# A change to a kernel

A Trainium2 kernel in Tile for eight cores. Each change is traced through the code before it is run; then its result is given, and at the end why.

## The inputs

From the reference program:

~~~python
D_MODEL = 1024
BATCH = 1
SEQ = 512
DEPTH = 1
NSA_HEADS = 8
NSA_KV_GROUPS = 2
NSA_REP = NSA_HEADS // NSA_KV_GROUPS
NSA_HEAD_DIM = 64
CMP_LEN = 32
CMP_STRIDE = 16
SLC_LEN = 64
SLC_TOPK = 8
WIN_LEN = 512
Q_BLK = 128
SEL_Q_BLK = 64
FORCE_SCORE = 1.0e4
NEG = -1.0e30
GDN_HEADS = 4
GDN_HEAD_DIM = 128
GDN_CONV = 4
GDN_CHUNK = 64
FFN_DIM = 2816
FFN_CONV = 3
DEEPNORM_ALPHA = (2.0 * DEPTH) ** 0.25
DEEPNORM_BETA = (8.0 * DEPTH) ** -0.25
LN_EPS = 1e-5
RMS_EPS = 1e-6
NSA_Q_W = NSA_HEADS * NSA_HEAD_DIM
NSA_KV_W = NSA_KV_GROUPS * NSA_HEAD_DIM
GDN_W = GDN_HEADS * GDN_HEAD_DIM
IN_WIDTHS = (NSA_Q_W, NSA_KV_W, NSA_KV_W, NSA_KV_W, NSA_KV_W, NSA_KV_W, NSA_KV_W,
             3 * NSA_HEADS, 3 * GDN_W, GDN_HEADS, GDN_HEADS, GDN_W, 2 * D_MODEL)
IN_WIDTH = sum(IN_WIDTHS)
kernel_name = "nsa_gdn_gated_hybrid_deepnorm"
~~~

The reference program's inputs, by name, type and shape, before any split over the cores:

~~~text
x: bfloat16 [1, 512, 1024]
w_in: bfloat16 [1, 1024, 5408]
nsa_cmp_pos: bfloat16 [1, 2, 32, 64]
nsa_cmp_w1: bfloat16 [1, 2, 2048, 64]
nsa_cmp_w2: bfloat16 [1, 2, 64, 64]
w_nsa_out: bfloat16 [1, 512, 1024]
gdn_conv_w: bfloat16 [1, 4, 1536]
gdn_a_log: bfloat16 [1, 4]
gdn_dt_bias: bfloat16 [1, 4]
gdn_norm_w: bfloat16 [1, 128]
w_gdn_out: bfloat16 [1, 512, 1024]
w_o: bfloat16 [1, 1024, 1024]
ln1_g: bfloat16 [1, 1024]
ln1_b: bfloat16 [1, 1024]
ffn_w_up: bfloat16 [1, 1024, 5632]
ffn_conv_w: bfloat16 [1, 3, 5632]
ffn_w_down: bfloat16 [1, 2816, 1024]
ln2_g: bfloat16 [1, 1024]
ln2_b: bfloat16 [1, 1024]
~~~

## The kernel

This version passes the check below. Parts that the changes do not touch are left out, as marked.

~~~python
import ml_dtypes
import numpy as np
import concourse.bass as bass
from concourse import mybir
BF = mybir.dt.bfloat16
F32 = mybir.dt.float32
AL = mybir.AluOpType
AF = mybir.ActivationFunctionType
AX = mybir.AxisListType.X
RG = [list(range(8))]
NEG = -1.0e30
ALPHA = 2.0 ** 0.25
LN_EPS = 1e-5
RMS_EPS = 1e-6
O_Q, O_CK, O_CV, O_SK, O_SV, O_WK, O_WV = 0, 512, 640, 768, 896, 1024, 1152
O_G, O_GQ, O_GK, O_GV, O_B, O_D, O_GG, O_M = 1280, 1304, 1816, 2328, 2840, 2844, 2848, 3360
def input_shard_spec():
    return {}
def _constants():
    i = np.arange(128)
    p, f = i[:, None], i[None, :]
    eye = (p == f).astype(np.float32)
# ... lines 23 to 43 left out
    def krows(pos):
        lo = pos % 256
        return np.stack([lo, pos - lo, np.ones_like(pos), np.ones_like(pos)])
# ... lines 47 to 53 left out
def kernel(tc, ins, outs):
    nc = tc.nc
    out = outs[0]
    V, S, G, T = nc.vector, nc.scalar, nc.gpsimd, nc.tensor
# ... lines 58 to 63 left out
    ds = bass.ds
    x = ins["x"][0]
    w_in = ins["w_in"][0].rearrange("(t p) d -> p t d", p=128)
# ... lines 67 to 71 left out
    ):
        pool = [sb0]
        def st(shape, dt, name, bufs=None, tag=None):
            if tag:
                return pool[-1].tile(shape, dt, name=name, tag=tag, bufs=bufs)
            return pool[-1].tile(shape, dt, name=name)
        def ps(shape=(128, 512), dt=F32):
            cnt[0] += 1
            return pp.tile(list(shape), dt, name=f"ps{cnt[0]}", tag="ps")
        def ld(dst, src):
            return nc.sync.dma_start(out=dst, in_=src)
        def lg(dst, src):
            return nc.gpsimd.dma_start(out=dst, in_=src)
        def act_set(name):
            tc.keep_in_program_order(S.preload_act_table_set(name))
        def gated(inst, gate):
            tc.add_manual_dep(inst.ins if hasattr(inst, "ins") else inst, gate.ins.name if hasattr(gate, "ins") else gate.name,
                              mybir.DependencyInfo(mybir.DependencyClass.Sync, mybir.DependencyReason.DATA),
                              reason="hold until the gate has run")
        def act_set_after(name, gate):
            gated(S.preload_act_table_set(name), gate)
        cb = st([128, cb_np.shape[1]], BF, "cb")
        wO1 = st([128, 8, 1024], BF, "wO1")
        wO = st([128, 8, 1024], BF, "wO")
        wU = st([128, 8, 704], BF, "wU")
        wD = st([128, 8, 3, 1024], BF, "wD")
        lnp = st([128, 4, 512], BF, "lnp")
        xres = st([128, 512], BF, "xres")
        cJ = st([128, 128], F32, "cJ")
# ... lines 101 to 103 left out
        eps_ln = st([128, 1], F32, "eps_ln")
        oT = st([128, 8, 2, 64], BF, "oT")
        oR = st([128, 8, 2, 64], BF, "oR")
        gT = st([128, 8, 3, 64], BF, "gT")
        gR = st([128, 8, 3, 64], BF, "gR")
        early = tc.sbuf_pool(name="sb1", bufs=1)
        pool.append(early.__enter__())
        xn = st([128, 4, 1024], BF, "xn")
# ... lines 112 to 120 left out
        hd = nc.sync.snap(pid % 4)
# ... lines 122 to 126 left out
        cI, cOne, cMU, cML, cMN, cMT, cB32, cO64, cO128 = (cb[:, 128 * j:128 * (j + 1)] for j in range(9))
        cMC = cb[:, 1152:1276]
        cTri = cb[:, 1276:1404]
        cSL = cb[:, 1404:1532]
        V.memset(eps_ln[:], LN_EPS)
        wz = st([128, 512], BF, "wz")
        V.memset(wz[:], 0.0)
        def warm(n, gate=None, cols=512):
            p = ps()
            for _ in range(n):
                w_ = T.matmul(p[:, 0:cols], lhsT=wz[:, 0:128], rhs=wz[:, 0:cols], start=True, stop=True)
                if gate is not None:
                    gated(w_, gate)
        warm(9)
        def fl(t):
            return t[:].rearrange("p n s -> p (n s)")
        xT = st([128, 8, 512], BF, "xT")
        def transpose_x():
            for k in range(8):
                p = ps((128, 512), BF)
                for t in range(4):
                    T.transpose(p[:, 128 * t:128 * t + 128], xn[:, t, 128 * k:128 * k + 128], cI)
                if k % 2 or k == 6:
                    last = V.tensor_copy(xT[:, k, :], p[:])
                else:
                    S.copy(xT[:, k, :], p[:])
            return last
        def projT(w, c0, m):
            p = ps()
            for k in range(8):
                T.matmul(p[0:m, :], lhsT=w[:, k, c0:c0 + m], rhs=xT[:, k, :], start=k == 0, stop=k == 7)
            return p
# ... lines 159 to 161 left out
        wd_v = ins["ffn_w_down"][0].rearrange("(r c) d -> c r d", c=352)
        def load_down(m, gate):
            n = 128 if m < 2 else 96
            for r in (0, 4):
                d = ld(wD[0:n, r:r + 4, m, :], wd_v[128 * m:128 * m + n, r:r + 4, :])
                gated(d, gate)
        def shared_loads():
            small = []
            for i in range(2):
                small.append((xres[64 * i:64 * i + 64, :], x[ds(pid * 64, 64), 512 * i:512 * i + 512]))
            small.append((cJ[:], cf_d[:, 384:512]))
            for m in range(3):
                n = 128 if m < 2 else 96
                for b in range(2):
                    c = 6 * m + 3 * b
                    small.append((cvf[c:c + 3, 0:n], fcw[:, ds(2816 * b + pid * 352 + m * 128, n)]))
            for j, nme in enumerate(("ln1_g", "ln1_b", "ln2_g", "ln2_b")):
                for i in range(2):
                    small.append((lnp[64 * i:64 * i + 64, j, :], ins[nme][0:1, 512 * i:512 * i + 512].to_broadcast([64, 512])))
            big = []
            for i, nme in enumerate(("w_nsa_out", "w_gdn_out")):
                big.append((wO1[:, 4 * i:4 * i + 4, :], ins[nme][0].rearrange("(r p) d -> p r d", p=128)))
            for k in range(0, 8, 4):
                big.append((wO[:, k:k + 4, :], wo_v[:, k:k + 4, :]))
            for i in range(2):
                big.append((wU[:, :, 352 * i:352 * i + 352], wu_v[:, :, ds(2816 * i + pid * 352, 352)]))
            for r in (0, 4):
                big.append((wD[:, r:r + 4, 0, :], wd_v[0:128, r:r + 4, :]))
            for j, (d_, s_) in enumerate(big):
                ld(d_, s_)
                if 0 < j:
                    for d2, s2 in small[4 * j - 4:4 * j]:
                        ld(d2, s2)
        V.memset(cvf[:], 0.0)
        def nsa_arm():
# ... lines 197 to 214 left out
            for i in range(2):
                ld(w1[64 * i:64 * i + 64, :, 64 * i:64 * i + 64],
                   ins["nsa_cmp_w1"][0, i].rearrange("(l d) o -> d l o", d=64))
            wM = st([128, 8, 512], BF, "wM")
            ld(wM[:, :, 0:256], w_in[:, :, ds(O_M + p4 * 256, 256)])
            ld(wM[:, :, 256:384], w_in[:, :, ds(O_M + 1024 + p4 * 256, 128)])
            ld(wM[:, :, 384:512], w_in[:, :, ds(O_GG + p4 * 128, 128)])
            shared_loads()
            qTs = [st([68, 512], BF, f"qT{h}") for h in range(2)]
            ksT = st([68, 512], BF, "ksT")
# ... lines 225 to 250 left out
            OFF = {0: (0, 0), 1: (0, 128), 2: (1, 0), 3: (2, 0)}
            pn = {}
            def scores(h, b):
                sp = [ps((128, w)) for w in (384, 384, 512)]
                P = st([128, 1280], BF, f"P{h}{b}")
                base = 0
                for q in range(4):
                    ti, o = OFF[q]
                    w = 128 * (q + 1)
                    pt = sp[ti]
                    T.matmul(pt[:, o:o + w], lhsT=qTs[h][:, 128 * q:128 * q + 128], rhs=kTs[b][:, 0:w], start=True, stop=False)
                    T.matmul(pt[:, o + w - 128:o + w], lhsT=cI, rhs=cMU, start=False, stop=True)
                    V.tensor_reduce(nm[:, h, b, q:q + 1], pt[:, o:o + w], AX, AL.max, negate=True)
                    S.activation(P[:, base:base + w], pt[:, o:o + w], AF.Exp, bias=nm[:, h, b, q:q + 1], accum_out=den[:, h, b, q:q + 1])
                    pn[h, b, q] = P[:, base:base + w]
                    base += w
            def norm(h, b):
                V.reciprocal(den[:, h, b, :], den[:, h, b, :])
                V.tensor_tensor(den[:, h, b, :], den[:, h, b, :], sgt[:, :, 8 * ((b + 1) % 3) + h], AL.mult)
                for q in range(4):
                    V.tensor_scalar(dgm[:, h, b, 128 * q:128 * q + 128], cI, den[:, h, b, q:q + 1], None, AL.mult)
            def flip(h, b):
                tp = [ps((128, 512)), ps((128, 512)), ps((128, 256))]
                pos = ((0, 0), (1, 0), (2, 0), (1, 384))
                for k in range(4):
                    ti, o = pos[k]
                    for q in range(k, 4):
                        T.matmul(tp[ti][:, o + 128 * (q - k):o + 128 * (q - k) + 128], lhsT=pn[h, b, q][:, 128 * k:128 * k + 128],
                                 rhs=dgm[:, h, b, 128 * q:128 * q + 128], start=True, stop=True)
                e = st([128, 1280], BF, f"e{h}{b}")
                S.copy(e[:, 0:512], tp[0][:])
                V.tensor_copy(e[:, 512:1024], tp[1][:])
                S.copy(e[:, 1024:1280], tp[2][:])
                return [e[:, o_:o_ + w_] for o_, w_ in ((0, 512), (512, 384), (1024, 256), (896, 128))]
            def weigh(h, b, e, first):
                for k in range(4):
                    T.matmul(otp[64 * h:64 * h + 64, 128 * k:512], lhsT=vex[:, k, b, :], rhs=e[k],
                             start=first and k == 0, stop=False)
            def merge(b, c, eng):
                p = projT(wM, 256 * b + 128 * c, 128)
                S.activation(gT[:, :, 2 * b + c, :], p[:].rearrange("p (s t) -> p s t", s=8), AF.Tanh, scale=0.5)
            scores(0, 0)
            vex = st([128, 4, 2, 64], BF, "vex")
            graw = st([128, 4, 18], F32, "graw")
# ... lines 295 to 337 left out
            norm(1, 0)
            scores(1, 1)
            weigh(0, 1, e, False)
            merge(0, 0, S)
            kcp = ps((64, 31))
            T.matmul(kcp[:], lhsT=w2[0:64, :], rhs=hg[0:64, :], start=True, stop=True)
            V.tensor_scalar(kcT[0:64, :], kcp[:], 0.5, None, AL.mult)
# ... lines 345 to 363 left out
                norm(h, 2)
                Pc.append(pc)
            weigh(1, 0, e, True)
            merge(0, 1, S)
            e = flip(1, 1)
            merge(1, 0, S)
            nwp = ps((128, 1), BF)
            T.transpose(nwp[:], nwr[:], cI[0:1, 0:1])
            nwc = st([128, 1], F32, "nwc")
            V.tensor_scalar(nwc[:], nwp[:], 0.5, None, AL.mult)
            p = projT(wM, 384, 128)
            th = st([128, 512], BF, "th")
            S.activation(th[:], p[:], AF.Tanh, scale=0.5)
            V.tensor_scalar(th[:], th[:], 1.0, nwc[:, 0:1], AL.add, AL.mult)
# ... lines 378 to 387 left out
                Pc[h] = ec
            weigh(1, 1, e, False)
            for h in range(2):
                T.matmul(otp[64 * h:64 * h + 64, :], lhsT=vce[:], rhs=Pc[h][:], start=False, stop=True)
            V.tensor_copy(oT[:, :, 0, :], otp[:].rearrange("p (s t) -> p s t", s=8))
        def gdn_arm():
            hd = nc.sync.snap(pid % 4)
            hg_ = nc.gpsimd.snap(pid % 4)
            act_set("silu_and_others")
            xlast = transpose_x()
            wG = st([128, 8, 256], BF, "wG")
            wM = st([128, 8, 128], BF, "wM")
            for j, o in ((1, O_GQ), (2, O_GV)):
                ld(wG[:, :, 128 * j - 128:128 * j], w_in[:, :, ds(o + hd * 128, 128)])
            ld(wM[:], w_in[:, :, ds(O_M + 1152 + hd * 256, 128)])
            lg(cb[:, 128:], cb_d[:, 128:])
            al2 = st([128, 2], BF, "al2")
            lg(al2[:, 0:1], ins["gdn_a_log"][0:1, ds(hg_, 1)].to_broadcast([128, 1]))
# ... lines 406 to 418 left out
            def diag_taps(j, eng):
                cwc = eng.tensor_copy(cw[:, 4 * j:4 * j + 4], cwb[:, 4 * j:4 * j + 4])
                if eng is V:
                    gated(cwc, xlast)
                for i in range(4 * j, 4 * j + 4):
                    eng.tensor_scalar(dg[:, i, :], cI, cw[:, i:i + 1], None, AL.mult)
            G.memset(gT[:, :, 1:3, :], 0.0)
            G.memset(oT[:, :, 1, :], 0.0)
            hqs = [st([128, 515], BF, f"hq{j}") for j in range(3)]
            for j in range(3):
                V.memset(hqs[j][:, 0:3], 0.0)
            def proj(j):
                p = ps()
                w, c0 = (wG, 128 * j - 128) if j else (wA, 0)
                for k in range(8):
                    T.matmul(p[:], lhsT=w[:, k, c0:c0 + 128], rhs=xT[:, k, :], start=k == 0, stop=k == 7)
                    if k == 5:
                        yield
                S.copy(hqs[j][:, 3:515], p[:])
                yield
            def conv(j):
                p2 = ps()
                for i in range(4):
                    T.matmul(p2[:], lhsT=dg[:, 4 * j + i, :], rhs=hqs[j][:, i:i + 512], start=i == 0, stop=i == 3)
                return p2
# ... lines 444 to 482 left out
            slh = st([128, 2, 4, 128], BF, "slh")
            for n in range(4):
                V.tensor_scalar(slh[:, 0, n, :], cSL, ghf[:, 0, n:n + 1], None, AL.mult)
            beta = st([128, 4], F32, "beta")
            V.tensor_scalar(beta[:], gth[:], 0.5, 0.5, AL.mult, AL.add)
            nbeta = st([128, 4], F32, "nbeta")
            V.tensor_scalar(nbeta[:], beta[:], -1.0, None, AL.mult)
# ... lines 490 to 492 left out
            S.activation(lnv[:], p[:], AF.Ln, bias=eps_rms[:, 0:1])
            rs = st([128, 512], BF, "rs")
            S.activation(rs[:], lnv[:], AF.Exp, scale=-0.5)
            for n in range(4):
                S.activation(slh[:, 1, n, :], cSL, AF.Copy, scale=ghf[:, 1, n:n + 1])
            gk = st([128, 512], BF, "gk")
            V.tensor_tensor(gk[:], ck[:], rs[:], AL.mult)
            for _ in pq:
                pass
            gpm = ps()
            for n in range(4):
                c = slice(128 * n, 128 * n + 128)
                T.matmul(gpm[:, c], lhsT=gk[:, c], rhs=gk[:, c], start=True, stop=True)
            dN = st([128, 4, 128], BF, "dN")
            p = ps()
            T.matmul(p[:].rearrange("p (n s) -> p n s", n=4), lhsT=cI, rhs=cMN.unsqueeze(1).to_broadcast([128, 4, 128]), start=True, stop=False)
            for i in range(2):
                T.matmul(p[:], lhsT=cTri, rhs=slh[:, i].rearrange("p n s -> p (n s)"), start=False, stop=i == 1)
            S.activation(fl(dN), p[:], AF.Exp)
            cqp = conv(1)
            for _ in proj(2):
                pass
            eq = st([128, 512], F32, "eq")
            S.activation(eq[:], cqp[:], AF.Exp, scale=-1.0)
            G.tensor_scalar(eq[:], eq[:], 1.0e30, None, AL.min)
            N = st([128, 4, 128], BF, "N")
# ... lines 519 to 524 left out
            gp = ps((128, 8))
            T.matmul(gp[:, 0:4], lhsT=cU, rhs=gg[:], start=True, stop=True)
            T.matmul(gp[:, 4:8], lhsT=cOneF, rhs=gg[:], start=True, stop=True)
            def b4(m, n=4):
                return m.unsqueeze(1).to_broadcast([128, n, 128])
            grp = []
            for a in range(2):
                h = slice(2 * a, 2 * a + 2)
                P = st([128, 2, 128], BF, f"P{a}_0", 2, f"P{a}")
                V.tensor_tensor(P[:], N[:, h, :], b4(cB32, 2), AL.mult)
                PT = st([128, 2, 128], BF, f"PT{a}_0", 2, f"PT{a}")
                V.tensor_tensor(PT[:], ntp[:, 256 * a:256 * a + 256].rearrange("p (n s) -> p n s", n=2), b4(cB32, 2), AL.mult)
                Z = st([128, 2, 128], BF, f"Z{a}_0", 3, f"Z{a}")
# ... lines 538 to 544 left out
            def mm2(p, a, b):
                for n in range(2):
                    T.matmul(p[:, 128 * n:128 * n + 128], lhsT=a[:, n, :], rhs=b[:, n, :], start=True, stop=True)
            def acc2(p, z, a, b):
                T.matmul(p[:, 0:256], lhsT=cI, rhs=fl(z), start=True, stop=False)
                for n in range(2):
                    T.matmul(p[:, 128 * n:128 * n + 128], lhsT=a[:, n, :], rhs=b[:, n, :], start=False, stop=n == 1)
            def cp(eng, o, i):
                if eng is S:
                    return S.copy(o, i)
                return V.tensor_copy(o, i)
            def sig_silu(e, p, nme):
                sg = st([128, 512], BF, "sg" + nme)
                S.activation(sg[:], e[:], AF.Exp, scale=-1.0)
                c = st([128, 512], BF, "c" + nme)
                V.tensor_tensor(c[:], p[:], sg[:], AL.mult)
                return c
            def gate_steps():
                p = ps()
                for k in range(8):
                    T.matmul(p[:], lhsT=wM[:, k, :], rhs=xT[:, k, :], start=k == 0, stop=k == 7)
                    if k % 2:
                        yield
                S.copy(gT[:, :, 0, :], p[:].rearrange("p (s t) -> p s t", s=8))
                yield
            fg = gate_steps()
            dl = st([128, 12], F32, "dl")
            ee = st([128, 12], F32, "ee")
            eg, ekd = ee[:, 0:4], ee[:, 8:12]
# ... lines 574 to 578 left out
            def natural(src):
                p = ps((128, 512), BF)
                for n in range(4):
                    T.transpose(p[:, 128 * n:128 * n + 128], src[:, 128 * n:128 * n + 128], cI)
                return p
            for lev in range(4):
                nxt = []
                for a in range(2):
                    P, PT, Z = grp[a]
# ... lines 588 to 608 left out
                for a in range(2):
                    Z = grp[a][2]
# ... lines 611 to 626 left out
                    pnk = natural(gk)
                if lev == 1:
                    cq = sig_silu(eq, cqp, "q")
                    for n in range(4):
                        V.tensor_scalar(bvk[:, n, 128:256], pnk[:, 128 * n:128 * n + 128], ebg[:, n:n + 1], None, AL.mult)
                    for n in range(1, 4):
                        gated(G.tensor_scalar(deg[:, n, :], cI, ee[:, n:n + 1], None, AL.mult), evc)
# ... lines 634 to 636 left out
                if lev == 2:
                    S.activation(ev[:], ev[:], AF.Ln, bias=1.0)
                    cvv = sig_silu(ev, cvp, "v")
                    S.activation(fl(dT), pd[:], AF.Exp)
                    next(fg, None)
                if lev == 3:
                    S.activation(kd[:, 0, :], pnk[:, 0:128], AF.Copy, scale=ekd[:, 0:1])
                    for n in (1, 2):
                        V.tensor_scalar(kd[:, n, :], pnk[:, 128 * n:128 * n + 128], ekd[:, n:n + 1], None, AL.mult)
                    next(fg)
                    pnv = natural(cvv)
                    sqq = st([128, 512], BF, "sqq")
                    S.activation(sqq[:], cq[:], AF.Square, scale=0.128)
                    for n in range(4):
                        V.tensor_scalar(bvk[:, n, 0:128], pnv[:, 128 * n:128 * n + 128], beta[:, n:n + 1], None, AL.mult)
            zs = [grp[0][2], grp[1][2]]
            def merge_head(j):
                mid = []
                for a in range(2):
                    Z = zs[a]
                    p1 = ps((128, 256))
                    for n in range(2):
                        T.matmul(p1[:, 128 * n:128 * n + 128], lhsT=No[j][:, 2 * a + n, :], rhs=Z[:, n, :], start=True, stop=True)
                    X = st([128, 2, 128], BF, f"X{a}_{j}")
                    cp(V, fl(X), p1[:])
                    p2 = ps((128, 256), BF)
                    for n in range(2):
                        T.transpose(p2[:, 128 * n:128 * n + 128], Z[:, n, :], cI)
                    Tn = st([128, 2, 128], BF, f"T{a}_{j}")
                    cp(S, fl(Tn), p2[:])
                    mid.append((X, Tn))
                return mid
            def merge_tail(j, mid):
                for a in range(2):
                    X, Tn = mid[a]
                    p3 = ps((128, 256))
                    acc2(p3, zs[a], Tn, X)
                    Z2 = st([128, 2, 128], BF, f"Zm{a}_{j}", 3, f"Z{a}")
                    zc = cp(S if a == 0 else V, fl(Z2), p3[:])
                    zs[a] = Z2
                return zc
            mid = merge_head(0)
            p = natural(cq)
            qn = st([128, 4, 128], BF, "qn")
            merge_tail(0, mid)
            S.copy(fl(qn), p[:])
            mid = merge_head(1)
            zc = merge_tail(1, mid)
            apm = ps()
            for n in range(4):
                c = slice(128 * n, 128 * n + 128)
                T.matmul(apm[:, c], lhsT=gk[:, c], rhs=cq[:, c], start=True, stop=True)
            AT = st([128, 4, 128], BF, "AT")
            gated(V.tensor_tensor(fl(AT), apm[:], fl(dT), AL.mult), zc)
            u = st([128, 4, 128], BF, "u")
            wneg = st([128, 4, 128], BF, "wneg")
            pw, pu = ps(), ps()
            for n in range(4):
                T.matmul(pw[:, 128 * n:128 * n + 128], lhsT=zs[n // 2][:, n % 2, :], rhs=bvk[:, n, 128:256], start=True, stop=True)
            for n in range(4):
                T.matmul(pu[:, 128 * n:128 * n + 128], lhsT=zs[n // 2][:, n % 2, :], rhs=bvk[:, n, 0:128], start=True, stop=True)
            S.activation(fl(wneg), pw[:], AF.Copy, scale=-1.0)
            V.tensor_copy(fl(u), pu[:])
            for _ in fg:
                pass
            BT = st([128, 3, 128], BF, "BT")
# ... lines 703 to 719 left out
            for n in (1, 2):
                T.matmul(pS[n][:], lhsT=kd[:, n, :], rhs=u[:, n, :], start=True, stop=False)
            opt = [ps((128, 256)) for _ in range(2)]
            osq = [st([128, 2, 128], BF, f"osq{a}") for a in range(2)]
            def outp(n):
                op = opt[n // 2][:, 128 * (n % 2):128 * (n % 2) + 128]
                T.matmul(op, lhsT=u[:, n, :], rhs=AT[:, n, :], start=True, stop=n == 0)
                if n > 0:
                    T.matmul(op, lhsT=Ss[n - 1][:], rhs=BT[:, n - 1, :], start=False, stop=True)
                S.activation(osq[n // 2][:, n % 2, :], op, AF.Square)
            def rms(a):
                sp = ps((128, 256))
                T.matmul(sp[:], lhsT=cOne, rhs=sqq[:, 256 * a:256 * a + 256], start=True, stop=False)
                T.matmul(sp[:], lhsT=cOne, rhs=fl(osq[a]), start=False, stop=True)
                rst = st([128, 256], F32, f"rst{a}")
                S.activation(rst[:], sp[:], AF.Ln, scale=1.0 / 128, bias=qsc[:, 0:1])
                S.activation(rst[:], rst[:], AF.Exp, scale=-0.5)
                V.tensor_tensor(oT[:, 4 * a:4 * a + 4, 0, :], opt[a][:].rearrange("p (s t) -> p s t", s=4),
                                rst[:].rearrange("p (s t) -> p s t", s=4), AL.mult)
            outp(0)
            T.matmul(pS[1][:], lhsT=PTn[:, 0, :], rhs=Ss[0][:], start=False, stop=True)
            V.tensor_copy(Ss[1][:], pS[1][:])
            outp(1)
            T.matmul(pS[2][:], lhsT=PTn[:, 1, :], rhs=Ss[1][:], start=False, stop=True)
            V.tensor_copy(Ss[2][:], pS[2][:])
            rms(0)
            outp(2)
            outp(3)
            rms(1)
        with tc.If(pid < 4) as cmp:
            with tc.sbuf_pool(name="arm0", bufs=1) as a:
                pool.append(a)
# ... lines 752 to 775 left out
        G.tensor_scalar(ax[:], xres[:], ALPHA, None, AL.mult)
        og = st([128, 4, 64], BF, "og")
        V.tensor_tensor(og[:], oR[:, 4:8, 0, :], oR[:, 0:4, 1, :], AL.mult)
        tg = st([128, 4, 64], BF, "tg")
        S.activation(tg[:], gR[:, 4:8, 0, :], AF.Tanh, scale=0.5)
        mx = ps()
        ym = {}
        for b in range(2):
            for c0 in (0, 4):
# ... lines 785 to 787 left out
                        ymm = T.matmul(y[:, 64 * c:64 * c + 64], lhsT=wO1[:, 4 * b + r, 128 * (c0 + c):128 * (c0 + c) + 128],
                                       rhs=og[:, r, :] if b else oR[:, r, 0, :], start=r == 0, stop=r == 3)
                if b == 0 and c0 == 0:
                    load_down(1, ymm)
                    act_set_after("natural_log_exp_and_others", ymm)
                m_ = st([128, 4, 64], BF, f"m{b}{c0}")
                mv_ = m_[:].rearrange("p (r c) t -> p r c t", c=2)
                yv_ = y[:].rearrange("p (r c t) -> p r c t", r=2, c=2)
                r0_ = c0 // 2
                if b == 0:
                    V.scalar_tensor_tensor(mv_, in0=gR[:, r0_:r0_ + 2, 0:2, :], scalar=1.0, in1=yv_, op0=AL.add, op1=AL.mult)
                else:
                    for c, gsrc in ((0, gR[:, r0_:r0_ + 2, 2, :]), (1, tg[:, r0_:r0_ + 2, :])):
                        V.scalar_tensor_tensor(mv_[:, :, c, :], in0=gsrc, scalar=1.0, in1=yv_[:, :, c, :], op0=AL.add, op1=AL.mult)
                ym[b, c0] = m_
        for c0 in (0, 4):
            mT = st([128, 4, 64], BF, f"mT{c0}")
            V.tensor_tensor(mT[:], ym[0, c0][:], ym[1, c0][:], AL.add)
            for c in range(4):
                for i in range(2):
                    T.matmul(mx[64 * i:64 * i + 64, :], lhsT=mT[:, c, :], rhs=wO[:, c0 + c, 512 * i:512 * i + 512],
                             start=c0 + c == 0, stop=c0 + c == 7)
        def tr4(src, name):
            p = ps((128, 512), BF)
            for j in range(4):
                T.transpose(p[:, 128 * j:128 * j + 128], src[:, 128 * j:128 * j + 128], cI)
            o = st([128, 512], BF, name)
            V.tensor_copy(o[:, 0:256], p[:, 0:256])
            S.copy(o[:, 256:512], p[:, 256:512])
            return o
        def layer_norm(r, gi, o, tag):
            stt = st([128, 6], F32, f"st{tag}")
            V.bn_stats(stt[:], r[:])
            mv = st([128, 2], F32, f"mv{tag}")
            V.bn_aggr(mv[:], stt[:])
            V.scalar_tensor_tensor(mv[:, 1:2], in0=mv[:, 0:1], scalar=mv[:, 0:1], in1=mv[:, 1:2], op0=AL.mult, op1=AL.add)
            p = ps((128, 2))
            T.matmul(p[:], lhsT=cJ, rhs=mv[:], start=True, stop=True)
            mm = st([128, 2], F32, f"mm{tag}")
            V.tensor_copy(mm[:], p[:])
            vv = st([128, 1], F32, f"vv{tag}")
            V.scalar_tensor_tensor(vv[:], in0=mm[:, 0:1], scalar=mm[:, 0:1], in1=mm[:, 1:2], op0=AL.mult, op1=AL.subtract)
            rr = st([128, 1], F32, f"rr{tag}")
            S.activation(rr[:], vv[:], AF.Ln, scale=-1.0, bias=eps_ln[:, 0:1])
            S.activation(rr[:], rr[:], AF.Exp, scale=-0.5)
            t1 = st([128, 512], F32, f"t1{tag}")
            V.scalar_tensor_tensor(t1[:], in0=r[:], scalar=mm[:, 0:1], in1=lnp[:, gi, :], op0=AL.subtract, op1=AL.mult)
            V.scalar_tensor_tensor(o[:], in0=t1[:], scalar=rr[:, 0:1], in1=lnp[:, gi + 1, :], op0=AL.mult, op1=AL.add)
        r1 = st([128, 512], F32, "r1")
        V.scalar_tensor_tensor(r1[:], in0=mx[:], scalar=0.5, in1=ax[:], op0=AL.mult, op1=AL.add)
        x1 = st([128, 512], BF, "x1")
# ... lines 839 to 841 left out
        for c in range(2):
            p = ps((128, 256), BF)
            for j in range(2):
                T.transpose(p[:, 128 * j:128 * j + 128], x1[:, 256 * c + 128 * j:256 * c + 128 * j + 128], cI)
            o = st([128, 256], BF, f"x1T{c}")
            if c:
                S.copy(o[:], p[:])
            else:
                V.tensor_copy(o[:], p[:])
            x1T.append(o)
            xe.append(st([128, 8, 256], BF, f"xe{c}"))
        ax1 = st([128, 512], F32, "ax1")
        G.tensor_scalar(ax1[:], x1[:], ALPHA, None, AL.mult)
        act_set("silu_and_others")
        with tc.collective(replica_groups=RG, shared_outs=[xe[0][:], xe[1][:]], sems=2) as cc:
# ... lines 857 to 863 left out
        NM = (128, 128, 96)
        def up_half(m, b, c, p):
            n = NM[m]
            for k in range(4):
                j, h = 2 * c + k // 2, k % 2
                umm = T.matmul(p[0:n, :].rearrange("p (r t) -> p r t", r=8),
                               lhsT=wU[:, 4 * h + j, 352 * b + 128 * m:352 * b + 128 * m + n],
                               rhs=xe[c][:, :, 64 * k:64 * k + 64], start=c == 0 and k == 0, stop=c == 1 and k == 3)
            return umm
        def up_out(m, b, p):
            n = NM[m]
            hh = st([128, 514], BF, f"hh{m}{b}")
            V.memset(hh[:, 0:2], 0.0)
            S.copy(hh[0:n, 2:514], p[0:n, :])
            hhs[m, b] = hh
        def conv(m, b):
            n = NM[m]
            hh = hhs[m, b]
            if m == 2:
                p2 = ps()
                for i in range(3):
                    T.matmul(p2[0:n, :], lhsT=df[0:n, 6 * m + 3 * b + i, 0:n], rhs=hh[0:n, i:i + 512], start=i == 0, stop=i == 2)
                return p2
            a = st([128, 512], BF, f"ca{m}{b}")
            c = 6 * m + 3 * b
            V.tensor_scalar(a[:], hh[:, 0:512], cwf[:, c:c + 1], None, AL.mult)
            V.scalar_tensor_tensor(a[:], in0=hh[:, 1:513], scalar=cwf[:, c + 1:c + 2], in1=a[:], op0=AL.mult, op1=AL.add)
            V.scalar_tensor_tensor(a[:], in0=hh[:, 2:514], scalar=cwf[:, c + 2:c + 3], in1=a[:], op0=AL.mult, op1=AL.add)
            return a
# ... lines 893 to 905 left out
        for m in range(3):
            pu = [ps(), ps()]
            if m == 0:
                for c in range(2):
                    for b in range(2):
                        umm = up_half(m, b, c, pu[b])
                load_down(2, umm)
                for b in range(2):
                    up_out(m, b, pu[b])
            else:
# ... lines 916 to 942 left out
~~~

## The check

Each version is built for the chip and then run in the instruction-level simulator with its race detector on. The run must end, and the outputs must be finite and agree with the reference within bounds. A version can fail by a data race, a semaphore race, a deadlock, NaN or inf, wrong values, a read of memory that it has not written, or a refusal by the build. The simulator fills memory that was never written with NaN and refuses most reads of bytes that still belong to an earlier tile. Tile gives a tile its slot at its first write; tiles of one tag take their slots in the order in which the code first writes them, while other ready work may be reordered; a deadlock over slots is found when the kernel is built. The race detector takes semaphore waits and drains, with what follows from them, as order. Queue order serves between TensorE's matmuls and transposes, except in the row-tile case below; on another engine it does not order a compute instruction's write after an earlier compute instruction's read, whatever the distance. It also counts as data races, when nothing orders them, two engines on one PSUM bank and 32-partition quadrant, reads included; two matmuls from different row tiles of one tiling mode into one bank and quadrant; and two Pool instructions in which different Q7 cores both read or both write the same 16 partitions, the cores being counted from each operand's start partition. A wait on an engine's compute instruction covers its earlier compute instructions. Most reads of SBUF or PSUM bytes last written under another tensor's name are refused, padding included.

## Change 1, to the kernel above

~~~diff
--- before.py
+++ after.py
@@ -104,8 +104,8 @@
         eps_ln = st([128, 1], F32, "eps_ln")
         oT = st([128, 8, 2, 64], BF, "oT")
         oR = st([128, 8, 2, 64], BF, "oR")
-        gT = st([128, 8, 3, 64], BF, "gT")
-        gR = st([128, 8, 3, 64], BF, "gR")
+        gT = st([128, 8, 2, 64], BF, "gT")
+        gR = st([128, 8, 2, 64], BF, "gR")
         early = tc.sbuf_pool(name="sb1", bufs=1)
         pool.append(early.__enter__())
         xn = st([128, 4, 1024], BF, "xn")
@@ -185,8 +185,6 @@
                 big.append((wO[:, k:k + 4, :], wo_v[:, k:k + 4, :]))
             for i in range(2):
                 big.append((wU[:, :, 352 * i:352 * i + 352], wu_v[:, :, ds(2816 * i + pid * 352, 352)]))
-            for r in (0, 4):
-                big.append((wD[:, r:r + 4, 0, :], wd_v[0:128, r:r + 4, :]))
             for j, (d_, s_) in enumerate(big):
                 ld(d_, s_)
                 if 0 < j:
@@ -215,10 +213,9 @@
             for i in range(2):
                 ld(w1[64 * i:64 * i + 64, :, 64 * i:64 * i + 64],
                    ins["nsa_cmp_w1"][0, i].rearrange("(l d) o -> d l o", d=64))
-            wM = st([128, 8, 512], BF, "wM")
+            wM = st([128, 8, 384], BF, "wM")
             ld(wM[:, :, 0:256], w_in[:, :, ds(O_M + p4 * 256, 256)])
-            ld(wM[:, :, 256:384], w_in[:, :, ds(O_M + 1024 + p4 * 256, 128)])
-            ld(wM[:, :, 384:512], w_in[:, :, ds(O_GG + p4 * 128, 128)])
+            ld(wM[:, :, 256:384], w_in[:, :, ds(O_GG + p4 * 128, 128)])
             shared_loads()
             qTs = [st([68, 512], BF, f"qT{h}") for h in range(2)]
             ksT = st([68, 512], BF, "ksT")
@@ -286,9 +283,9 @@
                 for k in range(4):
                     T.matmul(otp[64 * h:64 * h + 64, 128 * k:512], lhsT=vex[:, k, b, :], rhs=e[k],
                              start=first and k == 0, stop=False)
-            def merge(b, c, eng):
-                p = projT(wM, 256 * b + 128 * c, 128)
-                S.activation(gT[:, :, 2 * b + c, :], p[:].rearrange("p (s t) -> p s t", s=8), AF.Tanh, scale=0.5)
+            def merge(c):
+                p = projT(wM, 128 * c, 128)
+                S.activation(gT[:, :, c, :], p[:].rearrange("p (s t) -> p s t", s=8), AF.Tanh, scale=0.5)
             scores(0, 0)
             vex = st([128, 4, 2, 64], BF, "vex")
             graw = st([128, 4, 18], F32, "graw")
@@ -338,7 +335,7 @@
             norm(1, 0)
             scores(1, 1)
             weigh(0, 1, e, False)
-            merge(0, 0, S)
+            merge(0)
             kcp = ps((64, 31))
             T.matmul(kcp[:], lhsT=w2[0:64, :], rhs=hg[0:64, :], start=True, stop=True)
             V.tensor_scalar(kcT[0:64, :], kcp[:], 0.5, None, AL.mult)
@@ -364,14 +361,13 @@
                 norm(h, 2)
                 Pc.append(pc)
             weigh(1, 0, e, True)
-            merge(0, 1, S)
+            merge(1)
             e = flip(1, 1)
-            merge(1, 0, S)
             nwp = ps((128, 1), BF)
             T.transpose(nwp[:], nwr[:], cI[0:1, 0:1])
             nwc = st([128, 1], F32, "nwc")
             V.tensor_scalar(nwc[:], nwp[:], 0.5, None, AL.mult)
-            p = projT(wM, 384, 128)
+            p = projT(wM, 256, 128)
             th = st([128, 512], BF, "th")
             S.activation(th[:], p[:], AF.Tanh, scale=0.5)
             V.tensor_scalar(th[:], th[:], 1.0, nwc[:, 0:1], AL.add, AL.mult)
@@ -388,18 +384,19 @@
                 Pc[h] = ec
             weigh(1, 1, e, False)
             for h in range(2):
-                T.matmul(otp[64 * h:64 * h + 64, :], lhsT=vce[:], rhs=Pc[h][:], start=False, stop=True)
-            V.tensor_copy(oT[:, :, 0, :], otp[:].rearrange("p (s t) -> p s t", s=8))
+                pvl = T.matmul(otp[64 * h:64 * h + 64, :], lhsT=vce[:], rhs=Pc[h][:], start=False, stop=True)
+            warm(6, pvl)
+            S.copy(oT[:, :, 0, :], otp[:].rearrange("p (s t) -> p s t", s=8))
         def gdn_arm():
             hd = nc.sync.snap(pid % 4)
             hg_ = nc.gpsimd.snap(pid % 4)
             act_set("silu_and_others")
             xlast = transpose_x()
             wG = st([128, 8, 256], BF, "wG")
-            wM = st([128, 8, 128], BF, "wM")
+            wM = st([128, 8, 256], BF, "wM")
             for j, o in ((1, O_GQ), (2, O_GV)):
                 ld(wG[:, :, 128 * j - 128:128 * j], w_in[:, :, ds(o + hd * 128, 128)])
-            ld(wM[:], w_in[:, :, ds(O_M + 1152 + hd * 256, 128)])
+            ld(wM[:], w_in[:, :, ds(O_M + 1024 + hd * 256, 256)])
             lg(cb[:, 128:], cb_d[:, 128:])
             al2 = st([128, 2], BF, "al2")
             lg(al2[:, 0:1], ins["gdn_a_log"][0:1, ds(hg_, 1)].to_broadcast([128, 1]))
@@ -422,7 +419,6 @@
                     gated(cwc, xlast)
                 for i in range(4 * j, 4 * j + 4):
                     eng.tensor_scalar(dg[:, i, :], cI, cw[:, i:i + 1], None, AL.mult)
-            G.memset(gT[:, :, 1:3, :], 0.0)
             G.memset(oT[:, :, 1, :], 0.0)
             hqs = [st([128, 515], BF, f"hq{j}") for j in range(3)]
             for j in range(3):
@@ -432,7 +428,7 @@
                 w, c0 = (wG, 128 * j - 128) if j else (wA, 0)
                 for k in range(8):
                     T.matmul(p[:], lhsT=w[:, k, c0:c0 + 128], rhs=xT[:, k, :], start=k == 0, stop=k == 7)
-                    if k == 5:
+                    if k == 7 - 2 * j:
                         yield
                 S.copy(hqs[j][:, 3:515], p[:])
                 yield
@@ -483,6 +479,8 @@
             slh = st([128, 2, 4, 128], BF, "slh")
             for n in range(4):
                 V.tensor_scalar(slh[:, 0, n, :], cSL, ghf[:, 0, n:n + 1], None, AL.mult)
+            for n in range(2):
+                V.tensor_scalar(slh[:, 1, n, :], cSL, ghf[:, 1, n:n + 1], None, AL.mult)
             beta = st([128, 4], F32, "beta")
             V.tensor_scalar(beta[:], gth[:], 0.5, 0.5, AL.mult, AL.add)
             nbeta = st([128, 4], F32, "nbeta")
@@ -493,25 +491,42 @@
             S.activation(lnv[:], p[:], AF.Ln, bias=eps_rms[:, 0:1])
             rs = st([128, 512], BF, "rs")
             S.activation(rs[:], lnv[:], AF.Exp, scale=-0.5)
-            for n in range(4):
+            for n in (2, 3):
                 S.activation(slh[:, 1, n, :], cSL, AF.Copy, scale=ghf[:, 1, n:n + 1])
             gk = st([128, 512], BF, "gk")
             V.tensor_tensor(gk[:], ck[:], rs[:], AL.mult)
+            def gate_steps(c, eng):
+                p = ps()
+                for k in range(8):
+                    T.matmul(p[:], lhsT=wM[:, k, 128 * c:128 * c + 128], rhs=xT[:, k, :], start=k == 0, stop=k == 7)
+                    if k % 2:
+                        yield
+                pv = p[:].rearrange("p (s t) -> p s t", s=8)
+                if eng is S:
+                    S.copy(gT[:, :, c, :], pv)
+                else:
+                    V.tensor_copy(gT[:, :, c, :], pv)
+                yield
             for _ in pq:
                 pass
-            gpm = ps()
-            for n in range(4):
-                c = slice(128 * n, 128 * n + 128)
-                T.matmul(gpm[:, c], lhsT=gk[:, c], rhs=gk[:, c], start=True, stop=True)
+            f0 = gate_steps(0, V)
+            for _ in range(4):
+                next(f0)
+            fg = gate_steps(1, S)
             dN = st([128, 4, 128], BF, "dN")
             p = ps()
             T.matmul(p[:].rearrange("p (n s) -> p n s", n=4), lhsT=cI, rhs=cMN.unsqueeze(1).to_broadcast([128, 4, 128]), start=True, stop=False)
             for i in range(2):
                 T.matmul(p[:], lhsT=cTri, rhs=slh[:, i].rearrange("p n s -> p (n s)"), start=False, stop=i == 1)
+            gpm = ps()
+            for n in range(4):
+                c = slice(128 * n, 128 * n + 128)
+                T.matmul(gpm[:, c], lhsT=gk[:, c], rhs=gk[:, c], start=True, stop=True)
+            next(f0)
             S.activation(fl(dN), p[:], AF.Exp)
             cqp = conv(1)
-            for _ in proj(2):
-                pass
+            pv_ = proj(2)
+            next(pv_)
             eq = st([128, 512], F32, "eq")
             S.activation(eq[:], cqp[:], AF.Exp, scale=-1.0)
             G.tensor_scalar(eq[:], eq[:], 1.0e30, None, AL.min)
@@ -525,6 +540,8 @@
             gp = ps((128, 8))
             T.matmul(gp[:, 0:4], lhsT=cU, rhs=gg[:], start=True, stop=True)
             T.matmul(gp[:, 4:8], lhsT=cOneF, rhs=gg[:], start=True, stop=True)
+            for _ in pv_:
+                pass
             def b4(m, n=4):
                 return m.unsqueeze(1).to_broadcast([128, n, 128])
             grp = []
@@ -559,15 +576,6 @@
                 c = st([128, 512], BF, "c" + nme)
                 V.tensor_tensor(c[:], p[:], sg[:], AL.mult)
                 return c
-            def gate_steps():
-                p = ps()
-                for k in range(8):
-                    T.matmul(p[:], lhsT=wM[:, k, :], rhs=xT[:, k, :], start=k == 0, stop=k == 7)
-                    if k % 2:
-                        yield
-                S.copy(gT[:, :, 0, :], p[:].rearrange("p (s t) -> p s t", s=8))
-                yield
-            fg = gate_steps()
             dl = st([128, 12], F32, "dl")
             ee = st([128, 12], F32, "ee")
             eg, ekd = ee[:, 0:4], ee[:, 8:12]
@@ -627,6 +635,8 @@
                     pnk = natural(gk)
                 if lev == 1:
                     cq = sig_silu(eq, cqp, "q")
+                    sqq = st([128, 512], BF, "sqq")
+                    qsq = G.scalar_tensor_tensor(sqq[:], in0=cq[:], scalar=0.128 ** 2, in1=cq[:], op0=AL.mult, op1=AL.mult)
                     for n in range(4):
                         V.tensor_scalar(bvk[:, n, 128:256], pnk[:, 128 * n:128 * n + 128], ebg[:, n:n + 1], None, AL.mult)
                     for n in range(1, 4):
@@ -637,18 +647,17 @@
                 if lev == 2:
                     S.activation(ev[:], ev[:], AF.Ln, bias=1.0)
                     cvv = sig_silu(ev, cvp, "v")
-                    S.activation(fl(dT), pd[:], AF.Exp)
                     next(fg, None)
                 if lev == 3:
                     S.activation(kd[:, 0, :], pnk[:, 0:128], AF.Copy, scale=ekd[:, 0:1])
                     for n in (1, 2):
                         V.tensor_scalar(kd[:, n, :], pnk[:, 128 * n:128 * n + 128], ekd[:, n:n + 1], None, AL.mult)
+                    S.activation(fl(dT), pd[:], AF.Exp)
                     next(fg)
-                    pnv = natural(cvv)
-                    sqq = st([128, 512], BF, "sqq")
-                    S.activation(sqq[:], cq[:], AF.Square, scale=0.128)
+                    apm = ps()
                     for n in range(4):
-                        V.tensor_scalar(bvk[:, n, 0:128], pnv[:, 128 * n:128 * n + 128], beta[:, n:n + 1], None, AL.mult)
+                        c = slice(128 * n, 128 * n + 128)
+                        T.matmul(apm[:, c], lhsT=gk[:, c], rhs=cq[:, c], start=True, stop=True)
             zs = [grp[0][2], grp[1][2]]
             def merge_head(j):
                 mid = []
@@ -658,14 +667,14 @@
                     for n in range(2):
                         T.matmul(p1[:, 128 * n:128 * n + 128], lhsT=No[j][:, 2 * a + n, :], rhs=Z[:, n, :], start=True, stop=True)
                     X = st([128, 2, 128], BF, f"X{a}_{j}")
-                    cp(V, fl(X), p1[:])
+                    xc = cp(V, fl(X), p1[:])
                     p2 = ps((128, 256), BF)
                     for n in range(2):
                         T.transpose(p2[:, 128 * n:128 * n + 128], Z[:, n, :], cI)
                     Tn = st([128, 2, 128], BF, f"T{a}_{j}")
                     cp(S, fl(Tn), p2[:])
                     mid.append((X, Tn))
-                return mid
+                return mid, xc
             def merge_tail(j, mid):
                 for a in range(2):
                     X, Tn = mid[a]
@@ -675,28 +684,32 @@
                     zc = cp(S if a == 0 else V, fl(Z2), p3[:])
                     zs[a] = Z2
                 return zc
-            mid = merge_head(0)
-            p = natural(cq)
+            mid, xc = merge_head(0)
+            pnv = natural(cvv)
+            AT = st([128, 4, 128], BF, "AT")
+            apc = st([128, 512], BF, "apc")
+            S.copy(apc[:], apm[:])
+            G.tensor_tensor(fl(AT), apc[:], fl(dT), AL.mult)
+            for n in range(4):
+                gated(V.tensor_scalar(bvk[:, n, 0:128], pnv[:, 128 * n:128 * n + 128], beta[:, n:n + 1], None, AL.mult), xc)
             qn = st([128, 4, 128], BF, "qn")
             merge_tail(0, mid)
+            p = natural(cq)
+            mid, xc = merge_head(1)
             S.copy(fl(qn), p[:])
-            mid = merge_head(1)
-            zc = merge_tail(1, mid)
-            apm = ps()
-            for n in range(4):
-                c = slice(128 * n, 128 * n + 128)
-                T.matmul(apm[:, c], lhsT=gk[:, c], rhs=cq[:, c], start=True, stop=True)
-            AT = st([128, 4, 128], BF, "AT")
-            gated(V.tensor_tensor(fl(AT), apm[:], fl(dT), AL.mult), zc)
+            merge_tail(1, mid)
             u = st([128, 4, 128], BF, "u")
             wneg = st([128, 4, 128], BF, "wneg")
             pw, pu = ps(), ps()
+            def uw(p, n, o):
+                T.matmul(p[:, 128 * n:128 * n + 128], lhsT=zs[n // 2][:, n % 2, :], rhs=bvk[:, n, o:o + 128], start=True, stop=True)
             for n in range(4):
-                T.matmul(pw[:, 128 * n:128 * n + 128], lhsT=zs[n // 2][:, n % 2, :], rhs=bvk[:, n, 128:256], start=True, stop=True)
+                uw(pw, n, 128)
             for n in range(4):
-                T.matmul(pu[:, 128 * n:128 * n + 128], lhsT=zs[n // 2][:, n % 2, :], rhs=bvk[:, n, 0:128], start=True, stop=True)
+                uw(pu, n, 0)
             S.activation(fl(wneg), pw[:], AF.Copy, scale=-1.0)
-            V.tensor_copy(fl(u), pu[:])
+            V.tensor_copy(u[:, 0, :], pu[:, 0:128])
+            V.tensor_copy(u[:, 1:4, :].rearrange("p n s -> p (n s)"), pu[:, 128:512])
             for _ in fg:
                 pass
             BT = st([128, 3, 128], BF, "BT")
@@ -720,32 +733,39 @@
             for n in (1, 2):
                 T.matmul(pS[n][:], lhsT=kd[:, n, :], rhs=u[:, n, :], start=True, stop=False)
             opt = [ps((128, 256)) for _ in range(2)]
-            osq = [st([128, 2, 128], BF, f"osq{a}") for a in range(2)]
+            osq = [st([128, 256], BF, f"osq{a}") for a in range(2)]
+            rst = [st([128, 256], F32, f"rst{a}") for a in range(2)]
+            sps = [ps((128, 256)) for _ in range(2)]
             def outp(n):
                 op = opt[n // 2][:, 128 * (n % 2):128 * (n % 2) + 128]
                 T.matmul(op, lhsT=u[:, n, :], rhs=AT[:, n, :], start=True, stop=n == 0)
                 if n > 0:
                     T.matmul(op, lhsT=Ss[n - 1][:], rhs=BT[:, n - 1, :], start=False, stop=True)
-                S.activation(osq[n // 2][:, n % 2, :], op, AF.Square)
-            def rms(a):
-                sp = ps((128, 256))
-                T.matmul(sp[:], lhsT=cOne, rhs=sqq[:, 256 * a:256 * a + 256], start=True, stop=False)
-                T.matmul(sp[:], lhsT=cOne, rhs=fl(osq[a]), start=False, stop=True)
-                rst = st([128, 256], F32, f"rst{a}")
-                S.activation(rst[:], sp[:], AF.Ln, scale=1.0 / 128, bias=qsc[:, 0:1])
-                S.activation(rst[:], rst[:], AF.Exp, scale=-0.5)
+            def rms_sq(a):
+                S.activation(osq[a][:], opt[a][:], AF.Square)
+                T.matmul(sps[a][:], lhsT=cOne, rhs=sqq[:, 256 * a:256 * a + 256], start=True, stop=False)
+                T.matmul(sps[a][:], lhsT=cOne, rhs=osq[a][:], start=False, stop=True)
+            def rms_ln(a):
+                S.activation(rst[a][:], sps[a][:], AF.Ln, scale=1.0 / 128, bias=qsc[:, 0:1])
+            def rms_out(a):
+                S.activation(rst[a][:], rst[a][:], AF.Exp, scale=-0.5)
                 V.tensor_tensor(oT[:, 4 * a:4 * a + 4, 0, :], opt[a][:].rearrange("p (s t) -> p s t", s=4),
-                                rst[:].rearrange("p (s t) -> p s t", s=4), AL.mult)
+                                rst[a][:].rearrange("p (s t) -> p s t", s=4), AL.mult)
             outp(0)
             T.matmul(pS[1][:], lhsT=PTn[:, 0, :], rhs=Ss[0][:], start=False, stop=True)
             V.tensor_copy(Ss[1][:], pS[1][:])
             outp(1)
             T.matmul(pS[2][:], lhsT=PTn[:, 1, :], rhs=Ss[1][:], start=False, stop=True)
             V.tensor_copy(Ss[2][:], pS[2][:])
-            rms(0)
             outp(2)
+            rms_sq(0)
             outp(3)
-            rms(1)
+            rms_ln(0)
+            rms_sq(1)
+            rms_out(0)
+            rms_ln(1)
+            rms_out(1)
+            warm(6)
         with tc.If(pid < 4) as cmp:
             with tc.sbuf_pool(name="arm0", bufs=1) as a:
                 pool.append(a)
@@ -776,8 +796,8 @@
         G.tensor_scalar(ax[:], xres[:], ALPHA, None, AL.mult)
         og = st([128, 4, 64], BF, "og")
         V.tensor_tensor(og[:], oR[:, 4:8, 0, :], oR[:, 0:4, 1, :], AL.mult)
-        tg = st([128, 4, 64], BF, "tg")
-        S.activation(tg[:], gR[:, 4:8, 0, :], AF.Tanh, scale=0.5)
+        tg = st([128, 4, 2, 64], BF, "tg")
+        S.activation(tg[:], gR[:, 4:8, :, :], AF.Tanh, scale=0.5)
         mx = ps()
         ym = {}
         for b in range(2):
@@ -788,24 +808,21 @@
                         ymm = T.matmul(y[:, 64 * c:64 * c + 64], lhsT=wO1[:, 4 * b + r, 128 * (c0 + c):128 * (c0 + c) + 128],
                                        rhs=og[:, r, :] if b else oR[:, r, 0, :], start=r == 0, stop=r == 3)
                 if b == 0 and c0 == 0:
-                    load_down(1, ymm)
+                    load_down(0, ymm)
                     act_set_after("natural_log_exp_and_others", ymm)
                 m_ = st([128, 4, 64], BF, f"m{b}{c0}")
                 mv_ = m_[:].rearrange("p (r c) t -> p r c t", c=2)
                 yv_ = y[:].rearrange("p (r c t) -> p r c t", r=2, c=2)
                 r0_ = c0 // 2
-                if b == 0:
-                    V.scalar_tensor_tensor(mv_, in0=gR[:, r0_:r0_ + 2, 0:2, :], scalar=1.0, in1=yv_, op0=AL.add, op1=AL.mult)
-                else:
-                    for c, gsrc in ((0, gR[:, r0_:r0_ + 2, 2, :]), (1, tg[:, r0_:r0_ + 2, :])):
-                        V.scalar_tensor_tensor(mv_[:, :, c, :], in0=gsrc, scalar=1.0, in1=yv_[:, :, c, :], op0=AL.add, op1=AL.mult)
+                gsrc = tg[:, r0_:r0_ + 2, :, :] if b else gR[:, r0_:r0_ + 2, :, :]
+                V.scalar_tensor_tensor(mv_, in0=gsrc, scalar=1.0, in1=yv_, op0=AL.add, op1=AL.mult)
                 ym[b, c0] = m_
         for c0 in (0, 4):
             mT = st([128, 4, 64], BF, f"mT{c0}")
             V.tensor_tensor(mT[:], ym[0, c0][:], ym[1, c0][:], AL.add)
             for c in range(4):
                 for i in range(2):
-                    T.matmul(mx[64 * i:64 * i + 64, :], lhsT=mT[:, c, :], rhs=wO[:, c0 + c, 512 * i:512 * i + 512],
+                    womm = T.matmul(mx[64 * i:64 * i + 64, :], lhsT=mT[:, c, :], rhs=wO[:, c0 + c, 512 * i:512 * i + 512],
                              start=c0 + c == 0, stop=c0 + c == 7)
         def tr4(src, name):
             p = ps((128, 512), BF)
@@ -815,6 +832,7 @@
             V.tensor_copy(o[:, 0:256], p[:, 0:256])
             S.copy(o[:, 256:512], p[:, 256:512])
             return o
+        warm(5, womm)
         def layer_norm(r, gi, o, tag):
             stt = st([128, 6], F32, f"st{tag}")
             V.bn_stats(stt[:], r[:])
@@ -822,7 +840,9 @@
             V.bn_aggr(mv[:], stt[:])
             V.scalar_tensor_tensor(mv[:, 1:2], in0=mv[:, 0:1], scalar=mv[:, 0:1], in1=mv[:, 1:2], op0=AL.mult, op1=AL.add)
             p = ps((128, 2))
-            T.matmul(p[:], lhsT=cJ, rhs=mv[:], start=True, stop=True)
+            jm = T.matmul(p[:], lhsT=cJ, rhs=mv[:], start=True, stop=True)
+            if tag == "a":
+                warm(5, jm)
             mm = st([128, 2], F32, f"mm{tag}")
             V.tensor_copy(mm[:], p[:])
             vv = st([128, 1], F32, f"vv{tag}")
@@ -842,7 +862,7 @@
         for c in range(2):
             p = ps((128, 256), BF)
             for j in range(2):
-                T.transpose(p[:, 128 * j:128 * j + 128], x1[:, 256 * c + 128 * j:256 * c + 128 * j + 128], cI)
+                xtt = T.transpose(p[:, 128 * j:128 * j + 128], x1[:, 256 * c + 128 * j:256 * c + 128 * j + 128], cI)
             o = st([128, 256], BF, f"x1T{c}")
             if c:
                 S.copy(o[:], p[:])
@@ -850,6 +870,7 @@
                 V.tensor_copy(o[:], p[:])
             x1T.append(o)
             xe.append(st([128, 8, 256], BF, f"xe{c}"))
+        warm(5, xtt)
         ax1 = st([128, 512], F32, "ax1")
         G.tensor_scalar(ax1[:], x1[:], ALPHA, None, AL.mult)
         act_set("silu_and_others")
@@ -909,6 +930,7 @@
                 for c in range(2):
                     for b in range(2):
                         umm = up_half(m, b, c, pu[b])
+                load_down(1, umm)
                 load_down(2, umm)
                 for b in range(2):
                     up_out(m, b, pu[b])
~~~

### Trace

1. Hunks in order.
 - gT and gR go from [128,8,3,64] to [128,8,2,64].
 - `shared_loads` drops two `wD` entries from `big`.
 - The NSA arm's wM shrinks to 384 columns, `merge(c)` replaces `merge(b, c, eng)`, `warm(6, pvl)` is added, and the oT copy moves to ScalarE.
 - The GDN arm's wM grows to 256 columns, the gT memset goes, and `proj` yields at another k.
 - `slh` is split over two engines. `gate_steps` becomes two generators, f0 and fg. gpm moves, and proj(2) is split as `pv_`.
 - sqq moves to GpSimd, dT's Exp to lev 3. apm, AT, pnv and qn are reordered, with a new `apc`.
 - u is copied in two parts. The rms stage is split, with `sps` and `rst` allocated ahead.
 - The tail makes tg wider, uses one `scalar_tensor_tensor` per half, moves `load_down`, and adds gated warms.

2. Is the gate's column map still right? NSA rank r loads `O_M + p4 * 256` over 256 columns and writes gT[:, :, 0] and gT[:, :, 1] through `merge(0)` and `merge(1)`. GDN rank r loads `O_M + 1024 + hd * 256` over 256 columns, and f0 and fg write c = 0 and c = 1. For b = 1, c0 = 4: r0_ = 2, `tg[:, 2:4, :, :]`, and blocks 2r+c = 4..7 match `yv_` order. The factor is tanh(0.5·x) in both halves: NSA applies it before the exchange, and tg applies it after. O_GG now sits at wM 256, and `projT(wM, 256, 128)` reads there. Values agree.

3. Does dropping `G.memset(gT[:, :, 1:3, :], 0.0)` leave an unwritten part? Every rank writes both c planes over all 8 s. f0 makes four `next` calls (k = 1, 3, 5, 7), and the fifth runs `V.tensor_copy(gT[:, :, 0, :], pv)`. fg also has five yields and is exhausted by `for _ in fg`. The number of yields equals the old one, so `next(fg)` in lev 3 meets the same count. gT is fully written. The exchange itself is left out; the verdict does not guess its slicing.

4. Does `shared_loads` still issue every small load? The count of small is 2 + 1 + 6 + 8 = 17. big now has 2 + 2 + 2 = 6 entries, so j runs 1..5 and the slices reach `small[16:20]`; entry 16 is covered. The old reach was 28. wD m = 0 now comes from `load_down(0, ymm)` with n = 128, and m = 1, 2 come after `umm`. Each has a writer, and Tile orders the later reads after the DMA.

5. proj: for j = 0 the yield is after k = 7, for j = 1 after 5, and for j = 2 after 3. Two yields remain each. `pv_ = proj(2)`: the first `next` issues k = 0..3, and after gp the rest and the copy into hqs[2]. Its accumulation group has its own bank, so matmuls between cannot clear its bits. The printed conv(1) uses hqs[1]. Is conv(2) between? Old lines 519 to 524 are left out; N and ntp fill that place, and the first printed use of cvp is in lev 2.

6. gpm is written after dN's p. The outer `p` survives, since gate_steps has a local p and `next(f0)` touches only that. `S.activation(fl(dN), p[:], AF.Exp)` therefore reads the mask sum. slh[:, 1, 0:2] come from VectorE and 2, 3 from ScalarE, all before the cTri matmuls.

7. PSUM slots: can tag "ps" lock? Eight banks exist, and every ps tile takes one. The bufs line is left out.
 - Around f0 the order is f0, p, gpm, cqp, pv, ntp, gp. The readers of f0, p and gpm need no later tile.
 - In level 2 fg, pd, pnk and cvp are held, in level 3 fg, pd and pnk. dT's Exp reads only pd, so by data its release hangs on nothing later.
 - At the merge fg and apm are held, then p1, p2, p1, p2 make six and pnv seven. apc's copy needs only apm. bvk is gated on xc, whose p1 was written before pnv. The p3 tiles follow: the first makes eight, and the next needs a release that only p1, p2, apm or pnv readers give, all of which look backward.
 - p = natural(cq), then four head tiles: with fg that is six. qn's copy needs only p.
 - At the end pS (three), opt0, opt1, sps0, sps1 make seven and the warm tile eight. First writes run opt0, opt1, sps0, sps1 as allocated.
 
 opt[0] and opt[1] are released only after the later sps[0] and sps[1], for which slots are free; the other counts here show no lock.

8. Accumulation flags in opt: outp(2) finishes with `stop=True` before outp(3) starts in the same bank. As the Trainium skill's PSUM page states, `first_mm` clears bits of the whole bank but no data; the closed group of n = 2 adds nothing later. sps groups have two matmuls each in banks of their own.

9. Bank sharing: rms_sq(0) reads opt[0] on ScalarE, while outp(3) writes opt[1]. rms_out's VectorE read of opt[0] waits for rst's Exp, which follows sps, which needs osq, hence ScalarE's read is over. The split u copy, `u[:, 0, :]`, reads a bank whose matmuls n = 1..3 are written earlier in the code; Tile serializes two engines on one bank within a tensor, so it waits for all four.

10. Operand legality on GpSimd. `G.tensor_tensor(fl(AT), apc[:], fl(dT), AL.mult)` has SBUF operands only; apc exists because GpSimd cannot read PSUM, as the Trainium skill's PSUM page states. `G.scalar_tensor_tensor` reads cq twice from SBUF with an immediate; 0.128 ** 2 equals the old Square of 0.128·x. The Trainium skill does not list that form for GpSimd, so a refusal is a small remaining doubt. All start at partition 0, so each Q7 core works on its own partitions.

11. Does bvk[:, n, 0:128] exist before use? It is written from pnv ahead of `uw(pu, n, 0)`. AT is written before outp. `gated(..., xc)` points from an earlier VectorE copy to a later VectorE op, so it makes no cycle.

12. Warm calls: each takes a tile nobody reads, written by TensorE alone with start=True, under queue order. Gates pvl, womm, jm and xtt are earlier TensorE matmuls in the same block, so no wait points forward. Does wz still hold zeros after the arms? wz lives in pool "sb1", whose exit is in lines left out. If it closes before `warm(5, womm)`, the read would hit a released tile. `warm` already has gate and cols arguments, which no call printed before the change uses.

13. Space: gT and gR give back 2 KiB per partition; in the GDN arm wM adds 2 KiB and apc 1 KiB. tg adds half a KiB. Growth is about 1 to 2 KiB.

14. Weighing: no printed line yields a race, cycle, unwritten read or wrong value. The riskiest new access on the printed lines is the reordered merge over eight banks, closed by step 7, since apc, bvk and qn look only at earlier tiles. Unseen doubts are wz's pool and the GpSimd form. The forecast is a pass.

Verdict before the run: it passes the check (chance of passing: 77 in 100).

### Result

The version was refused by the build.

~~~text
ValueError: I-1090: Engine Pool is invalid for TensorScalarPtr instruction. Must be DVE. A scalar_tensor_tensor runs only on the Vector engine (DVE), and the compiler refuses the program. Use nc.vector.scalar_tensor_tensor
~~~

## Trying a fix

Step 10 raised this doubt: the refused TensorScalarPtr on Pool is `qsq = G.scalar_tensor_tensor(sqq[:], ...)`, the only such call on G printed. The repair must supply 0.128 ** 2 times cq squared from forms Pool takes, keeping sqq on GpSimd: `tensor_scalar`, then `tensor_tensor`.

~~~diff
--- before.py
+++ after.py
@@ -637,5 +637,6 @@
                     cq = sig_silu(eq, cqp, "q")
                     sqq = st([128, 512], BF, "sqq")
-                    qsq = G.scalar_tensor_tensor(sqq[:], in0=cq[:], scalar=0.128 ** 2, in1=cq[:], op0=AL.mult, op1=AL.mult)
+                    G.tensor_scalar(sqq[:], cq[:], 0.128 ** 2, None, AL.mult)
+                    G.tensor_tensor(sqq[:], sqq[:], cq[:], AL.mult)
                     for n in range(4):
                         V.tensor_scalar(bvk[:, n, 128:256], pnk[:, 128 * n:128 * n + 128], ebg[:, n:n + 1], None, AL.mult)
~~~

Both replacement forms already stand on GpSimd in this version, with SBUF operands starting at partition 0, so each Q7 core stays on its own partitions and Tile orders the in-place product. The cost is one extra bfloat16 rounding of sqq, small against the bounds, and no new tile. The refusal may have hidden a later fault, chiefly wz being read by `warm(5, womm)` after its pool closes. A pass remains the likelier outcome. Chance of passing: 76 in 100.

The patched version deadlocked.

~~~text
concourse.bass_interp.DeadlockException: Deadlock detected!
Core 0, ins I-1354, BassTilePoolBoundary (release boundary of pool sb1) from kernel.py::781 deadlocked waiting for instruction I-1501, InstMatmult from kernel.py::137 to complete in instruction I-1354
Core 0, ins I-1354, BassTilePoolBoundary (release boundary of pool sb1) from kernel.py::781 deadlocked waiting for instruction I-1527, InstMatmult from kernel.py::137 to complete in instruction I-1354
Core 0, ins I-1354, BassTilePoolBoundary (release boundary of pool sb1) from 
~~~

### A second try, on top of the first

The first fault is gone: the build no longer refuses the instruction on Pool, and a fault it hid now shows, the one step 12 left open. The release boundary of pool sb1, at line 781, waits for matmuls from line 137, the `w_ = T.matmul(...)` inside `warm`. I-1501 and I-1527 come after I-1354 and read `wz`, a tile of sb1. So the boundary waits for readers that stand behind it. Change 1 added `warm(5, womm)`, `warm(5, jm)` and `warm(5, xtt)` in the tail, likely the calls that meet it, since the close at 781 is left out. The third entry is cut. A repair can give `wz` a pool that outlives them: allocating it beside `eps_ln`, before `early` is pushed, keeps every warm call and needs no second zero tile.

~~~diff
--- before.py
+++ after.py
@@ -107,4 +107,5 @@
         gT = st([128, 8, 2, 64], BF, "gT")
         gR = st([128, 8, 2, 64], BF, "gR")
+        wz = st([128, 512], BF, "wz")
         early = tc.sbuf_pool(name="sb1", bufs=1)
         pool.append(early.__enter__())
@@ -130,5 +131,4 @@
         cSL = cb[:, 1404:1532]
         V.memset(eps_ln[:], LN_EPS)
-        wz = st([128, 512], BF, "wz")
         V.memset(wz[:], 0.0)
         def warm(n, gate=None, cols=512):
~~~

With `wz` in the outer pool, the boundary of sb1 no longer waits for the tail matmuls, and the tile keeps its zeros to the last warm call. The total during the arms is unchanged; after sb1 closes the tail holds 1 KiB more per partition, where much has been freed. Other printed tiles used in the tail already lie outside sb1. A race or wrong value hidden behind the deadlock remains possible, but none shows in the printed lines. Chance of passing: 83 in 100.

The patched version passed the check.

The run confirms both repairs together: the build accepts the split product, and the deadlock is gone. The patched version was not run on a chip. The patch cures both faults and adds no order for its own sake. It costs one more Pool instruction, one more bfloat16 rounding and 1 KiB per partition after sb1 closes. Linking the deadlock to the three tail calls rests partly on a close in left-out lines.

## Why change 1 failed

The first fault is one of engine support: a `scalar_tensor_tensor` may be issued on the Vector engine alone, by the build's message. Before the change, `S.activation(sqq[:], cq[:], AF.Square, scale=0.128)` kept the term off Pool.

The second fault is one of lifetime. A pool's release waits for all uses of its tiles, so a use that stands after the close, and that itself depends on work waiting for the release, makes a cycle. The deadlock message shows one side of this cycle, the release of sb1 waiting for matmuls of `warm`; that these wait for the release in turn is likely. `wz` came from the pool of `early`, and the change added gated `warm` calls to the tail; the run with `wz` in the outer pool passes. Before the change, the printed tail held no `warm` call and so no printed read of `wz` that late.

On a chip. The build refuses this version, so no program exists and nothing reaches a chip.

The trace in hindsight. Step 10 named the right call and checked memory, start partition and arithmetic, then left engine support as "a small remaining doubt". Step 14 carried that doubt into a pass and called the reordered merge the riskiest access. The printed code gave a hint: each earlier `scalar_tensor_tensor` is on `V`, while the compute calls printed on `G` before the change are `memset` and `tensor_scalar`. The form was new on Pool and deserved more weight.

Step 12 asked the right question about `wz` and `warm(5, womm)`, and the first try's run answered it: the old place deadlocks. The step expected a read of a released tile; the run shows instead a release that waits for the reads. Step 14 counted this too as an unseen doubt, although the name "sb1" and the new calls in the tail were both printed.

Step 9 called the first u copy ordered after all four matmuls. The patched version keeps the same two copies, and the run contradicts nothing there.

To carry over. When a change moves an operation to GpSimd, check that the engine accepts that instruction as well as its memory and values; `scalar_tensor_tensor` runs only on the Vector engine, so a form that the code has so far issued only on `V` is suspect. When a change adds late uses of a helper, check that each tile the helper reads comes from a pool that is still open there.
